# A change to a kernel

A Trainium2 kernel in Tile. Each change is traced through the code before it is run; then its result is given, and at the end why.

## The inputs

From the reference program:

~~~python
D_MODEL = 1024
BATCH = 1
SEQ = 1024
DEPTH = 1
HEAD_DIM = 64
NSA_HEADS = 8
NSA_KV = 2
NSA_REP = NSA_HEADS // NSA_KV
RWKV_HEADS = 8
NSA_WIDTH = NSA_HEADS * HEAD_DIM
RWKV_WIDTH = RWKV_HEADS * HEAD_DIM
MIX_WIDTH = NSA_WIDTH + RWKV_WIDTH
KV_WIDTH = NSA_KV * HEAD_DIM
ROPE_DIM = HEAD_DIM // 4
ROPE_THETA = 500000.0
CMP_BLOCK = 32
CMP_STRIDE = 16
CMP_HIDDEN = 256
SEL_BLOCK = 64
SEL_TOPK = 8
WINDOW = 512
Q_BLOCK = 128
DECAY_RANK = 64
ICLR_RANK = 64
RWKV_SHIFT_WIDTH = 3 * RWKV_WIDTH + DECAY_RANK + ICLR_RANK
IN_SIZES = (NSA_WIDTH, KV_WIDTH, KV_WIDTH, KV_WIDTH, KV_WIDTH, KV_WIDTH, KV_WIDTH,
            3 * NSA_HEADS, NSA_WIDTH, RWKV_SHIFT_WIDTH, RWKV_WIDTH)
IN_WIDTH = sum(IN_SIZES)
SCALE = HEAD_DIM ** -0.5
RMS_EPS = 1e-6
GN_EPS = 64e-5
NEG_INF = -1e30
FORCE_BONUS = 1e3
kernel_name = "hymba_nsa_rwkv7_hybrid"
_drawn_inputs = setup_inputs
def setup_inputs(seed: int = 0) -> dict:
    key = jax.random.key(seed)
    ks = jax.random.split(key, 24)
    f32 = jnp.float32
    def nrm(k, shape, scale):
        return jax.random.normal(k, shape, f32) * scale
    L = DEPTH
    return {
        "x": nrm(ks[0], (BATCH, SEQ, D_MODEL), 1.0),
        "norm_g": 1.0 + nrm(ks[1], (L, D_MODEL), 0.05),
        "w_in": nrm(ks[2], (L, D_MODEL, IN_WIDTH), D_MODEL ** -0.5),
        "cmp_pos_k": nrm(ks[3], (L, CMP_BLOCK, HEAD_DIM), 0.1),
        "cmp_w1_k": nrm(ks[4], (L, CMP_BLOCK * HEAD_DIM, CMP_HIDDEN), (CMP_BLOCK * HEAD_DIM) ** -0.5),
        "cmp_w2_k": nrm(ks[5], (L, CMP_HIDDEN, HEAD_DIM), CMP_HIDDEN ** -0.5),
        "cmp_pos_v": nrm(ks[6], (L, CMP_BLOCK, HEAD_DIM), 0.1),
        "cmp_w1_v": nrm(ks[7], (L, CMP_BLOCK * HEAD_DIM, CMP_HIDDEN), (CMP_BLOCK * HEAD_DIM) ** -0.5),
        "cmp_w2_v": nrm(ks[8], (L, CMP_HIDDEN, HEAD_DIM), CMP_HIDDEN ** -0.5),
        "shift_mu": jax.random.uniform(ks[9], (L, RWKV_SHIFT_WIDTH), f32),
        "decay_w0": jax.random.uniform(ks[10], (L, RWKV_WIDTH), f32, -4.0, 1.0),
        "decay_up": nrm(ks[11], (L, DECAY_RANK, RWKV_WIDTH), 0.1 * DECAY_RANK ** -0.5),
        "iclr_a0": nrm(ks[12], (L, RWKV_WIDTH), 0.5),
        "iclr_up": nrm(ks[13], (L, ICLR_RANK, RWKV_WIDTH), 0.5 * ICLR_RANK ** -0.5),
        "k_k": 0.85 + nrm(ks[14], (L, RWKV_WIDTH), 0.05),
        "k_a": 1.0 + nrm(ks[15], (L, RWKV_WIDTH), 0.05),
        "r_k": nrm(ks[16], (L, RWKV_WIDTH), 0.1),
        "gn_w": 1.0 + nrm(ks[17], (L, RWKV_WIDTH), 0.05),
        "gn_b": nrm(ks[18], (L, RWKV_WIDTH), 0.02),
        "w_out": nrm(ks[19], (L, MIX_WIDTH, D_MODEL), MIX_WIDTH ** -0.5),
        "final_g": 1.0 + nrm(ks[20], (D_MODEL,), 0.05),
    }
def setup_inputs(seed=0):
    import zlib
    import numpy as np
    out = dict(_drawn_inputs(seed))
    spreads = {}
    factors = {'cmp_pos_k': 8.0,
     'cmp_w1_k': 3.713,
     'cmp_w2_k': 3.753,
     'cmp_pos_v': 6.011,
     'decay_up': 8.0,
     'k_k': 6.378,
     'k_a': 2.952,
     'gn_w': 3.099,
     'gn_b': 7.681}
    for name, (base, spread) in spreads.items():
        noise = np.random.default_rng([zlib.crc32(name.encode()), seed]).standard_normal(out[name].shape)
        drawn = base * np.exp(spread * noise) if base else spread * noise
        out[name] = __import__('jax').numpy.asarray(drawn.astype(out[name].dtype))
    for name, factor in factors.items():
        out[name] = (out[name] * factor).astype(out[name].dtype)
    return out
~~~

## The kernel

This version passes the check below. Parts that the changes do not touch are left out, as marked.

~~~python
import math
from contextlib import ExitStack
import numpy as np
import concourse.bass as bass
import concourse.tile as tile
from concourse import mybir
from concourse.masks import make_identity
FT = mybir.dt.float32
FR = mybir.dt.float32r
BF = mybir.dt.bfloat16
I32 = mybir.dt.int32
AF = mybir.ActivationFunctionType
OP = mybir.AluOpType
AX = mybir.AxisListType
PSUM = bass.MemoryType.PSUM
DRAM = bass.MemoryType.DRAM
S = 1024
D = 1024
NEG = -1e30
C_Q, C_KC, C_VC, C_KS, C_VS, C_KW, C_VW, C_GL, C_GN, C_R = (
    0, 512, 640, 768, 896, 1024, 1152, 1280, 1304, 1816)
C_K, C_V, C_WD, C_GR = 2328, 2840, 3352, 3480
DECAY = math.exp(-0.5)
def shape_constants():
# ... lines 25 to 34 left out
    pair = np.tile(pair, (2, 1)).astype(f32)
# ... lines 36 to 61 left out
M_PAIR, M_ONES, M_CEN, M_LANE, M_END = 0, 128, 256, 384, 640
L_CM, L_IMP, L_END = 512, 1024, 1097
def trunk_kernel(ctx, tc, x, norm_g, w_in, cmp_pos_k, cmp_w1_k, cmp_w2_k, cmp_pos_v, cmp_w1_v,
# ... lines 65 to 67 left out
    V, A, G, T = nc.vector, nc.scalar, nc.gpsimd, nc.tensor
    def plain(a):
        return a.bitcast(FT) if a.dtype == FR else a
    def dma(o, i):
        return nc.sync.dma_start(plain(o), plain(i))
    def show(name, ap):
        if dbg and name in dbg:
            dma(dbg[name], ap)
    def pool(stack, name, side=None, space=None, bufs=1):
        kw = dict(name=name, bufs=bufs, reuse_waits="tile")
        if side:
            kw["side"] = side
        if space:
            kw["space"] = space
        return stack.enter_context(tc.tile_pool(**kw))
    const = ctx.enter_context(tc.tile_pool(name="const", bufs=1, side="left"))
    small = ctx.enter_context(tc.tile_pool(name="small", bufs=2, side="left"))
    dram = ctx.enter_context(tc.tile_pool(name="dram", bufs=1, space=DRAM))
# ... lines 86 to 88 left out
    def psJ(name="pj"):
        return jps.tile([128, 512], FT, tag="J", name=name, bufs=2)
    def st(dt=FT, name="st"):
        return pj.tile([128, 512], dt, tag="st", name=name, bufs=4)
    def mm(o, l, r, start=True, stop=True):
        return T.matmul(o, l, r, start=start, stop=stop)
    ident = const.tile([128, 128], FT, name="ident")
    make_identity(nc, ident)
    id2 = const.tile([128, 64], FT, name="id2")
    for e in range(2):
        G.tensor_copy(id2[e * 64:e * 64 + 64, :], ident[e * 64:e * 64 + 64, e * 64:e * 64 + 64])
    mi = pj.tile([128, M_LANE - M_ONES], FT, name="mi")
    ones2 = mi[:, 0:128]
    center = mi[:, 128:256]
    pair01 = pj.tile([128, 128], BF, name="pair01")
    rst = pj.tile([128, 512], BF, name="rst")
    G.memset(rst, 1.0)
    G.memset(rst.rearrange("p (c t) -> p c t", t=64)[:, :, 0:1], 0.0)
    cols = const.tile([128, 80], FT, name="cols")
    NP = 73
# ... lines 109 to 122 left out
    dv = const.tile([128, 13 + 4 * 4], FT, name="dv")
    def prepare_constants(prow):
        p = psJ("pcol")
        T.transpose(p[:, :NP], prow[:NP, :], ident[:NP, :NP])
        V.tensor_copy(cols[:, :NP], p[:, :NP])
        V.tensor_scalar(dv[:, 0:13], cols[:, 0:13], -1.0, 1.0, op0=OP.mult, op1=OP.add)
        V.tensor_scalar(dv[:, 13:21], cols[:, 13:21], 0.5, None, op0=OP.mult)
        V.tensor_scalar(dv[:, 21:25], cols[:, 25:29], -0.5, 1.0, op0=OP.mult, op1=OP.add)
        V.tensor_scalar(dv[:, 25:29], cols[:, 25:29], 0.5, None, op0=OP.mult)
    def mu(i):
        return cols[:, i:i + 1]
    def omm(i):
        return dv[:, i:i + 1]
    def hw0(f):
        return dv[:, 13 + f:14 + f]
    def ha0(f):
        return dv[:, 17 + f:18 + f]
    def kkc(f):
        return cols[:, 21 + f:22 + f]
    def ka1(f):
        return dv[:, 21 + f:22 + f]
    def ka2(f):
        return dv[:, 25 + f:26 + f]
    def rkc(f):
        return cols[:, 29 + f:30 + f]
    def gnw(f):
        return cols[:, 33 + f:34 + f]
    def gnb(f):
        return cols[:, 37 + f:38 + f]
    def rsqrt(pool, v, n, tag, wide=None):
        ii = pool.tile([128, n], I32, tag=tag + "i", name=tag + "i")
        y = pool.tile([128, n], FT, tag=tag + "y", name=tag + "y")
        a = pool.tile([128, n], FT, tag=tag + "a", name=tag + "a")
        V.tensor_scalar(ii, v.bitcast(I32), 1, None, op0=OP.arith_shift_right)
        if n == 1:
            hv = pool.tile([128, 1], FT, tag=tag + "h", name=tag + "h")
            V.tensor_scalar(hv, v, -0.5, None, op0=OP.mult)
        V.tensor_scalar(y.bitcast(I32), ii, -1.0, float(0x5F3759DF), op0=OP.mult, op1=OP.add)
        for i in range(3):
            if n == 1:
                V.scalar_tensor_tensor(a, y, hv, y, op0=OP.mult, op1=OP.mult)
            else:
                V.tensor_tensor(a, v, y, op=OP.mult)
                V.scalar_tensor_tensor(a, a, -0.5, y, op0=OP.mult, op1=OP.mult)
            if wide is None or i < 2:
                V.scalar_tensor_tensor(y, a, 1.5, y, op0=OP.add, op1=OP.mult)
            else:
                V.scalar_tensor_tensor(wide, a.unsqueeze(2).to_broadcast([128, n, 64]), 1.5,
                                       y.unsqueeze(2).to_broadcast([128, n, 64]),
                                       op0=OP.add, op1=OP.mult)
        return y
    dQ = dram.tile([512, S], FT, name="dQ")
    dU = dram.tile([128, 3, 512], FR, name="dU")
    dG = dram.tile([2, 40, S], FR, name="dG")
    dQH = dram.tile([512, S], FR, name="dQH")
    dQL = dram.tile([512, S], FR, name="dQL")
    dKHa, dKLa = dram.tile([256, S], FR, name="dKHa"), dram.tile([256, S], FR, name="dKLa")
    dKFa = dram.tile([256, S], FT, name="dKFa")
    dKH, dKL, dKF = ([t[b * 128:b * 128 + 128, :] for b in range(2)] for t in (dKHa, dKLa, dKFa))
    dKC = [dram.tile([128, S], FT, name=f"dKC{b}") for b in range(2)]
    dV = dram.tile([2, S, 128], FT, name="dV")
    dSG = dram.tile([4, 128, S], FT, name="dSG")
    dS = [dram.tile([128, 512], FT, name=f"dS{n}") for n in range(8)]
    dY = dram.tile([4, 128, S], FT, name="dY")
    dM = [dram.tile([4, 128, S], FT, name=f"dM{i}") for i in range(3)]
    dSR = dram.tile([4, 128, S], FT, name="dSR")
    hh = [pj.tile([128, 8, 512], FR, name=f"hh{i}") for i in range(2)]
    hl = [pj.tile([128, 8, 512], FR, name=f"hl{i}") for i in range(2)]
    wv = w_in.rearrange("l (k p) c -> p (l k) c", p=128)
    gt = const.tile([128, 8, 24], FT, name="gt")
    def start_stage():
        sp = pool(start_stack, "start", "right")
        sps = pool(start_stack, "startps", "right", PSUM)
        gb = sp.tile([128, D], FT, name="gb")
        xr = x.rearrange("b (n p) d -> (b n) p d", p=128)
        xts = [sp.tile([128, D], FT, name=f"x{t}") for t in range(8)]
        for c in (slice(0, 512), slice(512, D)):
            dma(xts[0][:, c], xr[0][:, c])
        dma(gb, norm_g.to_broadcast([128, D]))
        wh, wl = [], []
        raws = []
        for q in range(4):
            dma(xts[q + 1], xr[q + 1])
            raw = sp.tile([128, 2, 280], FT, name=f"vr{q}")
            for src, n, dst in ((C_VS, 128, 0), (C_VW, 152, 128)):
                dma(raw[:, :, dst:dst + n], wv[:, 2 * q:2 * q + 2, src:src + n])
            raws.append(raw)
        for t in range(5, 8):
            dma(xts[t], xr[t])
        prow = sp.tile([80, 128], FT, name="prow")
        ups = [sp.tile([128, 512], FT, name=f"up{i}") for i in range(2)]
        pair = sp.tile([128, 128], FT, name="pair")
        load_constants(prow, ups, pair)
        for raw in raws:
            h_ = sp.tile([128, 2, 280], FR, tag="vh", name="vh", bufs=4)
            l_ = sp.tile([128, 2, 280], FR, tag="vl", name="vl", bufs=4)
            A.activation(h_, raw, AF.Copy)
            G.tensor_tensor(l_, raw, h_.bitcast(FT), op=OP.subtract)
            for j in range(2):
                wh.append(h_[:, j, :])
                wl.append(l_[:, j, :])
        for t in range(8):
            xt = xts[t]
            h = sp.tile([128, D], FT, tag="h", name="h", bufs=3)
            ss = small.tile([128, 2], FT, tag="ss", name="ss", bufs=3)
            vv = small.tile([128, 1], FT, tag="vv", name="vv", bufs=3)
            parts = (slice(0, 512), slice(512, D)) if t == 0 else (slice(0, D),)
            for j, c in enumerate(parts):
                A.activation(h[:, c], xt[:, c], AF.Square, accum_out=ss[:, j:j + 1])
            V.tensor_scalar(vv, ss[:, 0:1], 1.0 / D, 1e-6, op0=OP.mult, op1=OP.add)
            if t == 0:
                V.scalar_tensor_tensor(vv, ss[:, 1:2], 1.0 / D, vv, op0=OP.mult, op1=OP.add)
            rs = rsqrt(small, vv, 1, "rs")
            for c in parts:
                V.scalar_tensor_tensor(h[:, c], xt[:, c], rs, gb[:, c], op0=OP.mult, op1=OP.mult)
            half, o = t // 4, slice((t % 4) * 128, (t % 4) * 128 + 128)
            p = sps.tile([128, 1024], FT, tag="ht", name="ht", bufs=2)
            for k in range(8):
                T.transpose(p[:, k * 128:(k + 1) * 128], h[:, k * 128:(k + 1) * 128], ident)
            pv = p.rearrange("p (k t) -> p k t", t=128)
            A.activation(hh[half][:, :, o], pv, AF.Copy)
            V.tensor_tensor(hl[half][:, :, o], pv, hh[half][:, :, o].bitcast(FT), op=OP.subtract)
        for t in range(8):
            half, o = t // 4, slice((t % 4) * 128, (t % 4) * 128 + 128)
            if t == 5:
                prepare_constants(prow)
                G.tensor_copy(pair01, pair)
            p = psJ("pv")
            for k in range(8):
                a, b = hh[half][:, k, o], hl[half][:, k, o]
                mm(p[:, :280], a, wh[k], start=(k == 0), stop=False)
                mm(p[:, :280], b, wh[k], start=False, stop=False)
                mm(p[:, :280], a, wl[k], start=False, stop=(k == 7))
            vs_ = st()
            A.activation(vs_[:, 0:256], p[:, 0:256], AF.Copy)
            dma(dV[:, t * 128:t * 128 + 128, :].rearrange("b t c -> t b c"),
                vs_[:, 0:256].rearrange("p (b c) -> p b c", b=2))
            A.activation(gt[:, t, :], p[:, 256:280], AF.Tanh, scale=0.5)
        V.tensor_scalar(gt, gt, 0.5, 0.5, op0=OP.mult, op1=OP.add)
        up = sp.tile([128, 3, 512], FR, name="up")
        for i in range(2):
            A.activation(up[:, i, :], ups[i], AF.Copy)
            r = slice(i * 64, i * 64 + 64)
            G.tensor_tensor(up[r, 2, :], ups[i][r], up[r, i, :].bitcast(FT), op=OP.subtract)
        dma(dU, up)
        ar_ = sp.tile([40, 2, S], FT, name="augr")
        dma(ar_, aug.rearrange("b p t -> p b t"))
        ag = sp.tile([40, 2, S], FR, name="aug")
        A.activation(ag, ar_, AF.Copy)
        dma(dG.rearrange("b p t -> p b t"), ag)
    def behind(later, earlier):
        if earlier is not None:
            tc.add_manual_dep(later.ins, earlier.ins.name,
                              mybir.DependencyInfo(mybir.DependencyClass.Sync,
                                                   mybir.DependencyReason.DATA), reason="buffer")
        return later
    class Group:
        def __init__(self, name, pieces, use):
            self.name, self.pieces, self.use, self.w = name, pieces, use, []
        def fetch(self, q, after=None):
            ks = slice(4 * q, 4 * q + 4)
            self.raw = pj.tile([128, 4, 128], FT, tag="wr", name=self.name + "r", bufs=1)
            for src, n, dst in self.pieces:
                behind(dma(self.raw[:, :, dst:dst + n], wv[:, ks, src:src + n]), after)
        def split(self, after=None):
            wh = pj.tile([128, 4, 128], FR, tag="wh", name=self.name + "h", bufs=3)
            wl = pj.tile([128, 4, 128], FR, tag="wl", name=self.name + "l", bufs=3)
            behind(A.activation(wh, self.raw, AF.Copy), after)
            self.w.append((wh, wl))
            return behind(V.tensor_tensor(wl, self.raw, wh.bitcast(FT), op=OP.subtract), after)
        def run(self):
            for half in range(2):
                p = psJ("p_" + self.name)
                for k in range(8):
                    wh, wl = (t[:, k % 4, :] for t in self.w[k // 4])
                    a, b = hh[half][:, k, :], hl[half][:, k, :]
                    yield mm(p, wh, a, start=(k == 0), stop=False)
                    yield mm(p, wl, a, start=False, stop=False)
                    ins = mm(p, wh, b, start=False, stop=(k == 7))
                    if k == 7:
                        self.use(p, half)
                    yield ins
    class Filler:
        def __init__(self, groups):
            self.groups, self.at, self.gen, self.i, self.cut = groups, -1, None, 0, None
        def weights(self, ins):
            if self.at + 1 == len(self.groups):
                return
            g = self.groups[self.at + 1]
            if self.i == 2:
                g.fetch(0, self.cut)
            elif self.i == 22:
                g.fetch(1, g.split(ins))
            elif self.i == 40:
                self.cut = g.split(ins)
        def step(self, n):
            while n and self.at < len(self.groups):
                if self.gen is None:
                    self.at += 1
                    if self.at == len(self.groups):
                        return
                    if self.at == 0:
                        for q in range(2):
                            self.groups[0].fetch(q)
                            self.cut = self.groups[0].split()
                    self.gen, self.i = self.groups[self.at].run(), 0
                try:
                    self.weights(next(self.gen))
                    self.i += 1
                    n -= 1
                except StopIteration:
                    self.gen = None
        def through(self, name):
            last = [g.name for g in self.groups].index(name)
            while self.at < last or (self.at == last and self.gen is not None):
                self.step(1)
    def shifted(i, outs):
        last = []
        def use(p, half):
            mt = pj.tile([128, 513], FT, tag="mt", name="mt", bufs=1)
            if half == 0:
                G.memset(mt[:, 0:1], 0.0)
            else:
                G.tensor_copy(mt[:, 0:1], last[0])
            A.activation(mt[:, 1:513], p, AF.Copy, scale=mu(i))
            if half == 0:
                last.append(small.tile([128, 1], FT, tag="last", name="last"))
                G.tensor_copy(last[0], mt[:, 512:513])
            V.scalar_tensor_tensor(outs[half], p, omm(i), mt[:, 0:512], op0=OP.mult, op1=OP.add)
        return use
    wS = pj.tile([128, S], FR, name="wS")
    aS = pj.tile([128, S], FR, name="aS")
    up_f = {}
    state = [None]
    HP = [slice(0, 64), slice(64, 128)]
    OP_ = [slice(64, 128), slice(0, 64)]
    def r2(name, bufs, shape=(128, 512), dt=FT):
        return rw.tile(list(shape), dt, tag=name, name=name, bufs=bufs)
    def e2(name, bufs, shape=(128, 512)):
        return re.tile(list(shape), FT, tag=name, name=name, bufs=bufs)
    def s2t():
        return e2("s2", 5)
    def psb1(tag, bufs=1):
        return lambda name: rps.tile([128, 512], FT, tag=tag, name=name, bufs=bufs)
    psE, psB, psN, psC, psY = psb1("E"), psb1("B", 2), psb1("N"), psb1("C"), psb1("Y")
    def v3(t, n=64):
        return t.rearrange("p (c t) -> p c t", t=n)
    FI = (slice(0, 256), slice(256, 512))
    def wkv_load(n, which=(0, 1, 2)):
        fp, qd = n // 4, n % 4
        ts_ = slice(qd * 256, qd * 256 + 256)
        rkv = U.setdefault(n, dict(rkv=[None] * 3))["rkv"]
        for i in which:
            rkv[i] = e2("mix" + "rkv"[i], 2)
            dma(rkv[i].rearrange("p (f t) -> p f t", f=2),
                dM[i].rearrange("f p t -> p f t")[:, 2 * fp:2 * fp + 2, ts_])
        if qd == 0 and 0 in which:
            up_f[fp] = rw.tile([128, 3, 256], FR, tag="up", name="up", bufs=1)
            dma(up_f[fp], dU[:, :, fp * 256:fp * 256 + 256])
    def wkv_elementwise(n):
        fp, qd = n // 4, n % 4
        r, k, _ = U[n]["rkv"]
        hs = slice(qd * 256, qd * 256 + 256)
        up = up_f[fp]
        sq = s2t()
        for fi in range(2):
            A.activation(sq[:, FI[fi]], k[:, FI[fi]], AF.Square, scale=kkc(2 * fp + fi))
        p = psE("pss")
        for c in range(4):
            mm(p[:, 2 * c:2 * c + 2], sq[:, c * 128:(c + 1) * 128], mi[:, 0:128:64])
        ss = small.tile([128, 8], FT, tag="kss", name="kss")
        V.tensor_scalar(ss, p[:, :8], 1e-24, None, op0=OP.max)
        yield
        rn = s2t()
        rsqrt(small, ss, 8, "krs", v3(rn))
        yield
        p = psE("pw")
        for fi in range(2):
            fs = slice(fi * 128, fi * 128 + 128)
            mm(p[:, FI[fi]], up[:, 0, fs], wS[:, hs], stop=False)
            mm(p[:, FI[fi]], up[0:64, 2, fs], wS[0:64, hs], start=False)
        cum = s2t()
        for fi in range(2):
            A.activation(cum[:, FI[fi]], p[:, FI[fi]], AF.Tanh, bias=hw0(2 * fp + fi), scale=0.5)
        V.tensor_scalar(cum, cum, -0.5 * DECAY, -0.5 * DECAY, op0=OP.mult, op1=OP.add)
        V.tensor_tensor_scan(cum, rst, cum, 0.0, op0=OP.mult, op1=OP.add)
        yield
        P = s2t()
        A.activation(P, cum, AF.Exp)
        iP = s2t()
        A.activation(iP, cum, AF.Exp, scale=-1.0)
        p = psE("pa_")
        for fi in range(2):
            fs = slice(fi * 128, fi * 128 + 128)
            mm(p[:, FI[fi]], up[:, 1, fs], aS[:, hs], stop=False)
            mm(p[:, FI[fi]], up[64:128, 2, fs], aS[64:128, hs], start=False)
        th = s2t()
        for fi in range(2):
            A.activation(th[:, FI[fi]], p[:, FI[fi]], AF.Tanh, bias=ha0(2 * fp + fi), scale=0.5)
        yield
        pn = psE("pn")
        for c in range(4):
            T.transpose(pn[:, c * 128:(c + 1) * 128], rn[:, c * 128:(c + 1) * 128], ident)
        kkn = s2t()
        for fi in range(2):
            V.scalar_tensor_tensor(kkn[:, FI[fi]], k[:, FI[fi]], kkc(2 * fp + fi), pn[:, FI[fi]],
                                   op0=OP.mult, op1=OP.mult)
# ... lines 430 to 447 left out
        PC = small.tile([128, 8], FT, tag="PC", name="PC", bufs=4)
# ... lines 449 to 461 left out
    def wkv_products(n):
# ... lines 463 to 466 left out
        dA = dram.tile([2, 2, 8, 32, 32], FT, tag="dA", name="dA", bufs=2)
        dT = dram.tile([2, 2, 8, 32, 32], FT, tag="dT", name="dT", bufs=2)
# ... lines 469 to 569 left out
    def wkv_chain(n):
# ... lines 571 to 573 left out
        py = psY("py")
        pairs = [(fi, e) for fi in range(2) for e in range(2)]
        for c in range(4):
            pc = psC("pc")
            pv = pc[:, 0:384].rearrange("p (f w) -> p f w", w=192)
            z = small.tile([128, 2, 64], FT, tag="z", name="z", bufs=1)
# ... lines 580 to 608 left out
            if c == 3:
                if n < 7:
                    sq, y = r2("nq", 1), r2("ny", 1)
                else:
                    sq = st(name="nsq")
                    y = pj.tile([128, 513], FT, tag="mt", name="ny7", bufs=1)[:, 0:512]
# ... lines 615 to 619 left out
    def wkv_norm(n):
# ... lines 621 to 626 left out
        vv = small.tile([128, 8], FT, tag="yss", name="yss")
# ... lines 628 to 647 left out
        yield
    def silu2(dst):
        def use(p, half):
            o = st(name="silu")
            A.activation(o, p, AF.Tanh, scale=0.5)
            V.scalar_tensor_tensor(o, o, 1.0, p, op0=OP.add, op1=OP.mult)
            dma(dst[:, half * 512:half * 512 + 512], o)
        return use
    def split_out(scale, dfull, dh, dl, rows0):
        def use(p, half):
            hs = slice(half * 512, half * 512 + 512)
            a, ah, al = st(FT, "spa"), st(FR, "sph"), st(FR, "spl")
            A.activation(a, p, AF.Copy, scale=scale)
            A.activation(ah, a, AF.Copy)
            V.tensor_tensor(al, a, ah.bitcast(FT), op=OP.subtract)
            dma(dfull[rows0:rows0 + 128, hs], a)
            dma(dh[rows0:rows0 + 128, hs], ah)
            dma(dl[rows0:rows0 + 128, hs], al)
        return use
    def rotate():
        ct, sn = c4([128, S], FT, "ropc"), c4([128, S], FT, "rops")
        sets = []
        for src, dh, dl in ((dQ, dQH, dQL), (dKFa, dKHa, dKLa)):
            v = src.rearrange("(h d) t -> h d t", d=64)
            n = v.shape[0] * 8
            a, w = c4([128, S], FT, "ropa"), c4([128, S], FT, "ropw")
# ... lines 674 to 676 left out
            for hf in range(2):
                rows = slice(hf * 64, hf * 64 + n)
                dma(a[rows], v[:, hf * 8:hf * 8 + 8, :])
                dma(w[rows], v[:, 8 - hf * 8:16 - hf * 8, :])
            sets.append((slice(0, 64 + n), n, a, w, dh, dl))
        for i, tb in enumerate((ct, sn)):
            for hf in range(2):
# ... lines 684 to 700 left out
    def compress(b, w1, w2):
        kc = []
        for g in range(2):
            k2 = c4([128, S], FT, "kc2")
            dma(k2[0:64, :], dKC[b][g * 64:g * 64 + 64, :])
            dma(k2[64:128, 0:1023], dKC[b][g * 64:g * 64 + 64, 1:1024])
            kc.append(k2.rearrange("p (b s) -> p s b", s=16))
        w1v = w1.rearrange("l (u p) c -> p (l u) c", p=128)
        w2t = cp.tile([128, 2, 64], FT, tag="w2", name="w2", bufs=1)
        dma(w2t, w2.rearrange("l (n p) d -> p (l n) d", p=128))
        s2 = cp.tile([128, 2, 126], FT, tag="cs2", name="cs2", bufs=1)
        def load(q):
            wt = c4([128, 4, 256], FT, "w1")
            dma(wt, w1v[:, q * 4:q * 4 + 4, :])
            return wt
        def pick(q):
            xt = cp.tile([128, 4, 2, 63], FT, tag="xc", name="xc", bufs=1)
            uh, o = q // 2, (q % 2) * 8
            pos = cols[:, 41 + 16 * b + 4 * q:45 + 16 * b + 4 * q]
            for g, en in enumerate((V, G)):
                en.tensor_tensor(xt[:, :, g, :], kc[g][:, o:o + 8:2, uh:uh + 63],
                                 pos.unsqueeze(2).to_broadcast([128, 4, 63]), op=OP.add)
            return xt
# ... lines 724 to 763 left out
    def load_keys(b):
        k1 = ka.tile([128, 2, S], FR, name=f"k1{b}")
        dma(k1[0:64], dKH[b].rearrange("(g d) t -> d g t", d=64))
        G.tensor_copy(k1[64:128], k1[0:64].bitcast(FT))
        k2 = ka.tile([104, 2, S], FR, name=f"k2{b}")
        dma(k2[0:64], dKL[b].rearrange("(g d) t -> d g t", d=64))
        dma(k2[64:104], dG[b].unsqueeze(1).to_broadcast([40, 2, S]))
        for g in range(2):
            K1[b, g], K2[b, g] = k1[:, g, :], k2[:, g, :]
    def load_values(b):
        t = ka.tile([128, 8, 128], FT, name=f"vt{b}")
        dma(t, dV[b].rearrange("(n p) c -> p n c", p=128))
        vt.append(t)
    def load_queries(i, n):
        L = {"n": n}
        qs = slice(i * 128, i * 128 + 128)
        hv = dQH.rearrange("(h d) t -> d h t", d=64)[:, :, qs]
        lv = dQL.rearrange("(h d) t -> d h t", d=64)[:, :, qs]
        L["qt"] = h2("qt", 1, (128, 4, 128))
        dma(L["qt"], dQ.rearrange("(r p) t -> p r t", p=128)[:, :, qs])
        L["q1"] = aq.tile([128, 8, 128], FR, tag="q1", name="q1", bufs=2)
        dma(L["q1"][0:64], hv)
        dma(L["q1"][64:128], lv)
        for b in range(2):
            L["q2", b] = aq.tile([104, 8, 128], FR, tag="q2", name="q2", bufs=3)
            if n == 0:
                G.tensor_copy(L["q2", b][0:64], L["q1"][0:64].bitcast(FT))
            else:
                dma(L["q2", b][0:64], hv)
        return L
    def compressed(i, L):
# ... lines 795 to 800 left out
        m8 = sm.tile([128, 8], FT, tag="m8", name="m8")
        s8 = p.rearrange("p (h c) -> p h c", c=64)
        V.tensor_reduce(m8, s8, axis=AX.X, op=OP.max)
        pe = h2("pc", 2, (128, 8, 64))
        V.tensor_tensor(pe, s8, m8.unsqueeze(2).to_broadcast([128, 8, 64]), op=OP.subtract)
        A.activation(pe, pe, AF.Exp)
        z8 = sm.tile([128, 8], FT, tag="z8", name="z8")
# ... lines 808 to 811 left out
        gv = gt[:, i, :].rearrange("p (h b) -> p h b", b=3)[:, :, 0]
        pw = h2("pc", 2, (128, 4, 2, 64))
        if i >= 4:
            V.tensor_tensor(pe, pe, z8.unsqueeze(2).to_broadcast([128, 8, 64]), op=OP.mult)
            sp = sm.tile([128, 2, 68], FT, tag="sp", name="sp")
# ... lines 817 to 821 left out
            im = sm.tile([128, 2, 16], FT, tag="im", name="im")
            hf_ = sm.tile([128, 2, 16], FT, tag="imh", name="imh")
# ... lines 824 to 829 left out
            for g in range(2):
                t8 = sm.tile([128, 8], FT, tag="t8", name="t8")
                V.max(t8, im[:, g, :])
                sl = sm.tile([128, 16], FT, tag="sl", name="sl")
# ... lines 834 to 837 left out
        else:
            pg = sm.tile([128, 8], FT, tag="pg", name="pg")
# ... lines 840 to 846 left out
        yield
        pct = h2("pc", 2)
        A.activation(pct, p, AF.Copy)
        p = psM("poc")
        for g in range(2):
            gs = slice(g * 64, g * 64 + 64)
            mm(p[gs, :], vc[gs, :], pct[gs, :])
        L["oc"] = h2("oc", 2)
        A.activation(L["oc"], p, AF.Copy)
        show(f"oc{i}", L["oc"])
        yield
    def span(i, b):
        return 0 if b == 0 else max(0, i - 4)
    def row_max(i, b, L):
        k0 = span(i, b)
        nk = i + 1 - k0
        edge = b == 1 and i >= 4
        lo = k0 + 1 if edge else k0
        q1 = L["q1"]
        bm = sm.tile([128, 8, 16], FT, tag="bm", name="bm")
        for g in range(2):
            for kt, mask in ((i, TRI),) + (((k0, EDGE),) if edge else ()):
                p = psS("pd")
                mm(p, identb, maskb[:, mask:mask + 1, :].to_broadcast([128, 4, 128]), stop=False)
                for r in range(4):
                    mm(p[:, r * 128:(r + 1) * 128], q1[:, g * 4 + r, :],
                       K1[b, g][:, kt * 128:(kt + 1) * 128], start=False, stop=(r == 3))
                j = 2 * (kt - k0)
                V.tensor_reduce(bm[:, g * 4:g * 4 + 4, j:j + 2],
                                p.rearrange("p (r b c) -> p r b c", b=2, c=64), axis=AX.X, op=OP.max)
                yield
        for c0 in range(lo, i, 4):
            w = min(4, i - c0)
            n = 4 // w
            for h0 in range(0, 8, n):
                p = psS("ps")
                for h in range(h0, h0 + n):
                    mm(p[:, (h - h0) * w * 128:(h - h0 + 1) * w * 128], q1[:, h, :],
                       K1[b, h // 4][:, c0 * 128:(c0 + w) * 128])
                j = 2 * (c0 - k0)
                V.tensor_reduce(bm[:, h0:h0 + n, j:j + 2 * w],
                                p[:, :n * w * 128].rearrange("p (h b c) -> p h b c", h=n, c=64),
                                axis=AX.X, op=OP.max)
                yield
        nm = nmt[b][L["n"] % 2]
        if b == 0 and i < 4:
            G.memset(nm[:, 64:96], 0.0)
        if b == 0 and i >= 4:
            for g in range(2):
                v = bm[:, g * 4:g * 4 + 4, :2 * nk]
                V.tensor_tensor(v, v, nm[:, 64 + 16 * g:64 + 16 * g + 2 * nk].unsqueeze(1)
                                .to_broadcast([128, 4, 2 * nk]), op=OP.add)
        V.tensor_reduce(nm[:, 96:104], bm[:, :, :2 * nk], axis=AX.X, op=OP.max, negate=True)
        p = psM("pnm")
        T.transpose(p[:104, :128], nm, ident)
        V.tensor_tensor(L["q2", b][64:104], p[64:104, None, :128].to_broadcast([40, 8, 128]),
                        rowsel[64:104, :].unsqueeze(2).to_broadcast([40, 8, 128]), op=OP.mult)
        yield
    def row_max_pieces(i, b):
        k0 = span(i, b)
        edge = b == 1 and i >= 4
        n = 4 if edge else 2
        for c0 in range(k0 + 1 if edge else k0, i, 4):
            n += 8 // (4 // min(4, i - c0))
        return n + 1
    class Branch:
        def __init__(self, i, b, L):
            self.i, self.b, self.L = i, b, L
            self.k0 = span(i, b)
            self.nk = i + 1 - self.k0
            self.pr, self.acc, self.po = {}, None, None
        def scores(self, kt):
            i, b, L = self.i, self.b, self.L
            w = slice((self.k0 + kt) * 128, (self.k0 + kt + 1) * 128)
            mask = TRI_T if kt == self.nk - 1 else EDGE_T if b == 1 and i >= 4 and kt == 0 else None
            pr = self.pr[kt] = h2("prob", 3, (128, 1024))
            for g in range(2):
                gh = slice(g * 4, g * 4 + 4)
# ... lines 925 to 946 left out
        def finish(self):
            i, b, L = self.i, self.b, self.L
            zz = sm.tile([128, 2, 4], FT, tag="zz", name="zz")
# ... lines 950 to 956 left out
            rr = sm.tile([128, 4, 2], FT, tag="rr", name="rr")
# ... lines 958 to 985 left out
    def load_w_out():
        wn = w_out.rearrange("l (n x) c -> (l n) x c", x=512)
        for half in range(2):
            hs = slice(half * 512, half * 512 + 512)
            for k in (4, 5, 6, 7, 0, 1, 2, 3):
                raw = f4([128, D], FT, "wor")[:, 0:512]
                if k < 4:
                    for g in range(2):
                        r0 = g * 256 + k * 64
                        behind(dma(raw[g * 64:g * 64 + 64, :], wn[0, r0:r0 + 64, hs]), last_exp[0])
                else:
                    behind(dma(raw, wn[1, (k - 4) * 128:(k - 3) * 128, hs]), last_exp[0])
                if half == 0:
                    wo_h[k], wo_l[k] = w4([128, D], FR, "woh"), w4([128, D], FR, "wol")
                A.activation(wo_h[k][:, hs], raw, AF.Copy)
                G.tensor_tensor(wo_l[k][:, hs], raw, wo_h[k][:, hs].bitcast(FT), op=OP.subtract)
                yield
    xr = x.rearrange("b (n p) d -> (b n) p d", p=128)
    orr = out.rearrange("b (n p) d -> (b n) p d", p=128)
    mix = {}
    def split_mix(i, k0, src):
        mh, ml = mix[i]
        A.activation(mh[:, k0:k0 + 4, :], src, AF.Copy)
        V.tensor_tensor(ml[:, k0:k0 + 4, :], src, mh[:, k0:k0 + 4, :].bitcast(FT), op=OP.subtract)
    def mix_rwkv(i):
        qs = slice(i * 128, i * 128 + 128)
        mix[i] = [at.tile([128, 8, 128], FR, tag=n, name=n, bufs=2) for n in ("mh", "ml")]
        yr, sr = a2("yr", 1, (128, 4, 128)), a2("sg", 2, (128, 4, 128))
        dma(yr, dY.rearrange("f p t -> p f t")[:, :, qs])
        dma(sr, dSR.rearrange("f p t -> p f t")[:, :, qs])
        G.tensor_tensor(yr, yr, sr, op=OP.mult)
        A.activation(yr, yr, AF.Copy, scale=0.5)
        split_mix(i, 4, yr)
    def output(i, tags=(0, 0)):
# ... lines 1020 to 1022 left out
        ss = sm.tile([128, 2], FT, tag="oss", name="oss")
# ... lines 1024 to 1037 left out
        vv = sm.tile([128, 1], FT, tag="ovv", name="ovv")
# ... lines 1039 to 1053 left out
    def g_rkv(f, i):
        ts = [None, None]
        sh = shifted(i * 4 + f, ts)
        def use(p, half):
            t = ts[half] = st(name="mix")
            sh(p, half)
            dma(dM[i][f, :, half * 512:half * 512 + 512], t)
        return Group("rkv"[i] + str(f), [((C_R, C_K, C_V)[i] + f * 128, 128, 0)], use)
# ... lines 1062 to 1064 left out
        def use(p, half):
            t = ts[half] = st()
            sh(p, half)
            hs = slice(half * 512, half * 512 + 512)
            lo = st(FR)
            A.activation(t[0:64], t[0:64], AF.Tanh)
            for r, o, d in ((HP[0], HP[1], wS), (HP[1], HP[0], aS)):
                A.activation(d[r, hs], t[r], AF.Copy)
                V.tensor_tensor(lo[r], t[r], d[r, hs].bitcast(FT), op=OP.subtract)
                dma(d[o, hs], lo[r])
        return Group("wda", [(C_WD, 128, 0)], use)
    def g_gr(f):
        return Group(f"gr{f}", [(C_GR + f * 128, 128, 0)], silu2(dSR[f]))
    def g_kc(b):
        def use(p, half):
            a = st(name="kca")
            A.activation(a, p, AF.Copy)
            dma(dKC[b][:, half * 512:half * 512 + 512], a)
        return Group(f"kc{b}", [((C_KC, C_VC)[b], 128, 0)], use)
    def g_k(b):
        return Group(("ks", "kw")[b], [((C_KS, C_KW)[b], 128, 0)], split_out(1.0, dKF[b], dKH[b], dKL[b], 0))
    def g_q(r):
        return Group(f"q{r}", [(C_Q + r * 128, 128, 0)], split_out(0.125, dQ, dQH, dQL, r * 128))
    def g_gn(r):
        return Group(f"gn{r}", [(C_GN + r * 64, 64, 0), (C_GN + 256 + r * 64, 64, 64)], silu2(dSG[r]))
    groups = ([g_wda()] + [g_rkv(f, i) for f in range(4) for i in range(3)] + [g_kc(0), g_kc(1)]
              + [g_k(0), g_k(1)] + [g_q(r) for r in range(4)] + [g_gn(r) for r in range(4)]
              + [g_gr(r) for r in range(4)])
    groups = {g.name: g for g in groups}
    filler = Filler([groups[n] for n in
                     ("wda k0 k1 r0 r1 v0 v1 r2 k2 r3 k3 v2 v3 kc0 kc1 ks kw q0 q1 q2 q3 "
                      "gn1 gn0 gn2 gn3 gr0 gr1 gr2 gr3").split()])
    U = {}
    gate = {}
    def piece(gen):
        with ExitStack() as s_:
            s_.enter_context(tc.high_priority(offset=100000))
            for ins in gate.values():
                s_.enter_context(tc.issue_after(ins.ins))
            return next(gen, None)
    def whole(gen):
        with tc.high_priority(offset=100000):
            for _ in gen:
                pass
    def weave(n, sides, quota):
        chain = wkv_chain(n)
        for j in range(12):
            with tc.high_priority(offset=200000):
                next(chain)
            filler.step(quota // 2)
            for gen in sides.get(j, ()):
                piece(gen)
            filler.step(quota - quota // 2)
        whole(chain)
    TRI, EDGE, TRI_T, EDGE_T = range(4)
    maskb = const.tile([128, 4, 128], BF, name="maskb")
    cmb = const.tile([128, 8, 64], BF, name="cmb")
    kcD = const.tile([128, 2, 2, 64], FT, name="kcD")
    vc = const.tile([128, 64], FT, name="vc")
    cmp_stack = ExitStack()
    def c4(shape, dt, name):
        return cp.tile(shape, dt, tag="c4", name=name, bufs=6)
    def load_masks():
        for h, (m, src) in enumerate(((maskb.rearrange("p a b -> p (a b)"), 0),
                                      (cmb.rearrange("p a b -> p (a b)"), L_CM))):
            lc = st(name="lc")
            dma(lc, late[:, src:src + 512])
            G.tensor_copy(m, lc)
    def open_keys():
        nonlocal cp
        elem_stack.close()
        cp = pool(cmp_stack, "cp", "right")
    cp = None
    filler.through("r1")
    for n in range(2):
        wkv_load(n, (0, 1))
    elem = wkv_elementwise(0)
    for _ in range(7):
        piece(elem)
    whole(wkv_products(0))
    filler.through("v1")
    for n in range(2):
        wkv_load(n, (2,))
    whole(elem)
    whole(wkv_values(0))
    filler.through("r2")
    whole(wkv_elementwise(1))
    filler.through("k2")
    prod = wkv_products(1)
    whole(prod)
    filler.through("r3")
    whole(wkv_inverse(0))
    filler.through("k3")
    load_masks()
    E = mybir.EngineType
    with tc.manual_schedule(engines={E.PE, E.Pool}):
        keys = []
        nxt_elem = wkv_load(2) or wkv_elementwise(2)
        def call(f):
            f()
            yield
        for n in range(8):
            sides = {}
            def side(gen, *steps):
                for j in steps:
                    sides.setdefault(j, []).append(gen)
            elem = nxt_elem
            if n < 7:
                side(wkv_values(n + 1), 0, 1)
                inv = wkv_inverse(n + 1)
            if n < 6:
                side(elem, *((0, 1, 2, 3, 3, 4, 5, 8) if n == 0 else (0, 1, 2, 3, 4, 5, 8)))
            if 0 < n < 7:
                side(prod, 0, 1, 2, 3, 4, 5)
            if n > 0:
                side(wkv_norm(n - 1), 0, 2, 4)
            if n < 6:
                prod = wkv_products(n + 2)
                side(prod, 6, 7, 7, 10, 11)
            if n < 5:
                def ahead(n=n):
                    if n == 1:
                        filler.through("v3")
                    wkv_load(n + 3)
                nxt_elem = wkv_elementwise(n + 3)
                side(call(ahead), 2)
                side(nxt_elem, 11)
            if n < 7:
                side(inv, 9, 10, 11)
            if n == 6:
                side(call(open_keys), 1)
                def begin(gen):
                    keys.append(gen)
                    next(gen)
                def nxt(k, *steps):
                    for j in steps:
                        side(call(lambda: next(keys[k])), j)
                side(call(lambda: (filler.through("q3"), begin(rotate()))), 1)
                nxt(0, 6, 7, 8, 9)
                side(call(lambda: begin(compress(0, cmp_w1_k, cmp_w2_k))), 9)
            if n == 7:
                nxt(1, 0, 1, 2, 3, 4, 5)
                side(call(lambda: begin(compress(1, cmp_w1_v, cmp_w2_v))), 3)
                nxt(2, 6, 7, 8, 9, 10, 11)
            weave(n, sides, (7, 7, 7, 8, 8, 8, 7, 7)[n])
        for g in keys:
            assert next(g, None) is None
        norm = wkv_norm(7)
        next(norm)
        next(norm)
    cmp_stack.close()
    rwkv_stack.close()
    ka = pool(ctx, "ka", "right")
    sm = pool(ctx, "sm", "right", bufs=2)
    ps = pool(ctx, "ps2", "right", PSUM)
    def psb(tag, bufs):
        return lambda name: ps.tile([128, 512], FT, tag=tag, name=name, bufs=bufs)
    psT, psS, psM = psb("T", 2), psb("S", 2), psb("M", 2)
    PEQ = {mybir.EngineType.PE}
    nmt = [[ka.tile([128, 104], FT, name=f"nm{b}{j}") for j in range(2)] for b in range(2)]
    for b in range(2):
        for j in range(2):
            G.memset(nmt[b][j][:, 0:96], 0.0)
    identb = ka.tile([128, 128], BF, name="identb")
    V.tensor_copy(identb, ident)
    ones64 = ka.tile([128, 64], FT, name="ones64")
    G.memset(ones64, 1.0)
    keep = ka.tile([128, L_END - L_IMP], FT, name="keep")
    impb, row31, rowsel = keep[:, 0:64], keep[:, 64:65], keep[:, 65:73]
    aq_stack = ExitStack()
    aq = pool(aq_stack, "aq", "right")
    def h2(name, bufs, shape=(128, 512)):
        return aq.tile(list(shape), FT, tag=name, name=name, bufs=bufs)
    TILES = (1, 5, 4, 3, 6, 2, 7, 0)
    with tc.manual_schedule(engines=PEQ):
        L = load_queries(TILES[0], 0)
        dma(keep, late[:, L_IMP:])
        load_keys(0)
        load_keys(1)
        L1 = load_queries(TILES[1], 1)
        comp, rm0, rm1 = compressed(TILES[0], L), row_max(TILES[0], 0, L), row_max(TILES[0], 1, L)
        com1 = compressed(TILES[1], L1)
        filler.step(26)
        for gen, n in ((norm, 10), (comp, 10), (rm0, 5), (rm0, 5), (comp, 5), (rm0, 5), (rm0, 5),
                       (comp, 5), (rm1, 5), (com1, 5), (rm1, 5), (rm1, 5), (rm1, 5), (rm0, 8),
                       (com1, 5), (rm1, 5), (com1, 10)):
            next(gen)
            filler.step(n)
            if gen is comp and n == 5 and not vt:
                load_values(0)
                load_values(1)
        for gen in (norm, comp, rm0, rm1, com1):
            assert next(gen, None) is None
        filler.through("gr3")
    proj_stack.close()
    at = pool(ctx, "at", "left")
    pso = pool(ctx, "pso", "left", PSUM)
    def psO(name):
        return pso.tile([128, 512], FT, tag="O", name=name, bufs=1)
    def psP(name):
        return pso.tile([128, 512], FT, tag="P", name=name, bufs=1)
    def a2(name, bufs, shape=(128, 512)):
        return at.tile(list(shape), FT, tag=name, name=name, bufs=bufs)
    def f4(shape, dt, name):
        return at.tile(shape, dt, tag="f4", name=name, bufs=2)
    def w4(shape, dt, name):
        return at.tile(shape, dt, tag="w4", name=name, bufs=16)
    fg = a2("fg", 1, (128, D))
    dma(fg, final_g.unsqueeze(0).to_broadcast([128, D]))
    outs = [output(i, (0, n > 5)) for n, i in enumerate(TILES)]
    class Side:
        def __init__(self):
            self.pieces = []
        def add(self, gen, n, start=0.0, stop=1.0):
            for k in range(n):
                self.pieces.append((start + (stop - start) * (k + 0.5) / n, len(self.pieces), gen))
        def at(self, gen, steps, nk):
            for k in steps:
                self.pieces.append((min(0.95, k / nk), len(self.pieces), gen))
        def emit(self, upto):
            self.pieces.sort(key=lambda x: x[:2])
            while self.pieces and self.pieces[0][0] <= upto:
                next(self.pieces.pop(0)[2], None)
    late_values = []
    def run(br, side):
        for kt in range(br.nk):
            br.scores(kt)
            late_values.append((br, kt))
            side.emit((kt + 0.6) / br.nk)
            if len(late_values) > 1:
                u, k = late_values.pop(0)
                u.values(k)
            side.emit((kt + 1) / br.nk)
    before = None
    wout = load_w_out()
    with tc.manual_schedule(engines=PEQ):
        for n, i in enumerate(TILES):
            if n == 7:
                L1 = None
            elif n:
                j = TILES[n + 1]
                L1 = load_queries(j, n + 1)
            else:
                j = TILES[1]
            for b in range(2):
                side = Side()
                br = Branch(i, b, L)
                if before is not None:
                    side.at(before.finish(), (1.2, 1.6, 3.0) if br.nk > 1 else (0.61, 0.61, 0.95), br.nk)
                if b == 0:
                    if n:
                        side.add(row_max(i, 1, L), row_max_pieces(i, 1), 0.0, 0.8)
                    if 0 < n < 7:
                        side.add(compressed(j, L1), 3, 0.0, 0.9)
                elif n < 7:
                    side.add(row_max(j, 0, L1), row_max_pieces(j, 0), 0.0, 0.8)
                if (n, b) in ((0, 1), (1, 0), (1, 1), (2, 0)):
                    side.add(wout, (2 if n == 0 else 4 if n == 1 else 6), 0.0, 0.8)
                if n > 1:
                    side.add(outs[n - 2], 8, 0.0 if br.nk > 1 else 0.3)
                if b == 0 and n:
                    mix_rwkv(TILES[n - 1])
                if b == 1 and n == 7:
                    mix_rwkv(i)
                run(br, side)
                before = br
            L = L1
        u, k = late_values.pop(0)
        u.values(k)
        fin = before.finish()
        for m, o in enumerate(outs[6:]):
            for k, _ in enumerate(o):
                if m == 0 and k in (4, 6, 12):
                    next(fin)
    aq_stack.close()
_INS = ['x', 'norm_g', 'w_in', 'cmp_pos_k', 'cmp_w1_k', 'cmp_w2_k', 'cmp_pos_v', 'cmp_w1_v',
        'cmp_w2_v', 'shift_mu', 'decay_w0', 'decay_up', 'iclr_a0', 'iclr_up', 'k_k', 'k_a', 'r_k',
        'gn_w', 'gn_b', 'w_out', 'final_g']
_CONST = ['rope', 'misc', 'late', 'aug']
_OUTS = [((1, 1024, 1024), 'float32')]
def kernel(**inputs):
    import concourse.bacc as _bacc
    from concourse.bass_utils import run_bass_kernel_spmd as _run
    nc = _bacc.Bacc("TRN2", target_bir_lowering=False, num_devices=1)
    arrays, args = {}, []
    given = {**{n: inputs[n] for n in _INS}, **shape_constants()}
    for name in _INS + _CONST:
        a = np.ascontiguousarray(given[name])
        arrays[f"in_{name}_dram"] = a
        args.append(nc.dram_tensor(f"in_{name}_dram", a.shape, mybir.dt.from_np(a.dtype),
                                   kind="ExternalInput").ap())
    for i, (shape, dtype) in enumerate(_OUTS):
        dt = mybir.dt.from_np(np.dtype(dtype))
        args.append(nc.dram_tensor(f"out_{i}_dram", shape, dt, kind="ExternalOutput").ap())
    with tile.TileContext(nc, schedule_with_timeline_sim=True) as tc:
        with ExitStack() as ctx:
            trunk_kernel(ctx, tc, *args)
    r = _run(nc, [arrays], core_ids=[0])
    return r.results[0]["out_0_dram"]
~~~

## The check

Each version is built for the chip and then run in the instruction-level simulator with its race detector on. The run must end, and the outputs must be finite and agree with the reference within bounds. A version can fail by a data race, a semaphore race, a deadlock, NaN or inf, wrong values, a read of memory that it has not written, or a refusal by the build. The simulator fills memory that was never written with NaN and refuses most reads of bytes that still belong to an earlier tile. Tile gives a tile its slot at its first write; tiles of one tag take their slots in the order in which the code first writes them, while other ready work may be reordered; a deadlock over slots is found when the kernel is built.

## Change 1, to the kernel above

~~~diff
--- before.py
+++ after.py
@@ -279,7 +279,17 @@
     class Group:
         def __init__(self, name, pieces, use):
             self.name, self.pieces, self.use, self.w = name, pieces, use, []
+            self.early = []
+        def fetch_all(self, place):
+            for q in range(2):
+                t = place[:, q * 512:(q + 1) * 512].rearrange("p (k c) -> p k c", c=128)
+                for src, n, dst in self.pieces:
+                    dma(t[:, :, dst:dst + n], wv[:, 4 * q:4 * q + 4, src:src + n])
+                self.early.append(t)
         def fetch(self, q, after=None):
+            if self.early:
+                self.raw = self.early[q]
+                return
             ks = slice(4 * q, 4 * q + 4)
             self.raw = pj.tile([128, 4, 128], FT, tag="wr", name=self.name + "r", bufs=1)
             for src, n, dst in self.pieces:
@@ -1237,23 +1247,25 @@
         return aq.tile(list(shape), FT, tag=name, name=name, bufs=bufs)
     TILES = (1, 5, 4, 3, 6, 2, 7, 0)
     with tc.manual_schedule(engines=PEQ):
+        for name in ("gr2", "gr3"):
+            groups[name].fetch_all(h2("prob", 3, (128, 1024)))
         L = load_queries(TILES[0], 0)
         dma(keep, late[:, L_IMP:])
         load_keys(0)
         load_keys(1)
         L1 = load_queries(TILES[1], 1)
         comp, rm0, rm1 = compressed(TILES[0], L), row_max(TILES[0], 0, L), row_max(TILES[0], 1, L)
-        com1 = compressed(TILES[1], L1)
+        com1, rm2 = compressed(TILES[1], L1), row_max(TILES[1], 0, L1)
         filler.step(26)
         for gen, n in ((norm, 10), (comp, 10), (rm0, 5), (rm0, 5), (comp, 5), (rm0, 5), (rm0, 5),
                        (comp, 5), (rm1, 5), (com1, 5), (rm1, 5), (rm1, 5), (rm1, 5), (rm0, 8),
-                       (com1, 5), (rm1, 5), (com1, 10)):
+                       (com1, 4), (rm1, 4), (com1, 4)) + ((rm2, 3),) * 13:
             next(gen)
             filler.step(n)
             if gen is comp and n == 5 and not vt:
                 load_values(0)
                 load_values(1)
-        for gen in (norm, comp, rm0, rm1, com1):
+        for gen in (norm, comp, rm0, rm1, com1, rm2):
             assert next(gen, None) is None
         filler.through("gr3")
     proj_stack.close()
@@ -1316,7 +1328,7 @@
                         side.add(row_max(i, 1, L), row_max_pieces(i, 1), 0.0, 0.8)
                     if 0 < n < 7:
                         side.add(compressed(j, L1), 3, 0.0, 0.9)
-                elif n < 7:
+                elif 0 < n < 7:
                     side.add(row_max(j, 0, L1), row_max_pieces(j, 0), 0.0, 0.8)
                 if (n, b) in ((0, 1), (1, 0), (1, 1), (2, 0)):
                     side.add(wout, (2 if n == 0 else 4 if n == 1 else 6), 0.0, 0.8)
~~~

### Trace

1. Hunks in order.
 - `Group.__init__`: adds the list `early`. `fetch_all(place)` cuts a [128,1024] tile into two [128,4,128] fp32 views and issues one DMA per piece into each.
 - `Group.fetch`: with `early` filled, it sets `self.raw` to a view and skips both the `wr` tile and the `after` dependency.
 - Before `load_queries`: two `h2("prob", 3, (128, 1024))` tiles (4 KiB per partition each) are filled for `gr2` and `gr3`.
 - `rm2 = row_max(TILES[1], 0, L1)`, i.e. row_max(5, 0), is created. Filler quotas change and 13 `rm2` pieces are added. The closing assert covers `rm2`.
 - In the branch loop, `elif n < 7` becomes `elif 0 < n < 7`, so the side copy of that row_max at n=0, b=1 goes.

2. Had the filler already fetched gr2 when `fetch_all` runs? Each group has 2*8*3 = 48 steps. The list holds 29 groups: k3 is index 10, gr0 is 25, gr3 is 28. After `through("k3")` the weaves take 12*(7+7+7+8+8+8+7+7) = 708 steps. At n=1, j=2, 84+14+3 = 101 steps have passed, beyond the 96 that end v3. At n=6, j=1 there are 550 steps, past q3, which ends at 480. Neither `through` adds steps. 708 = 14*48+36, so gr0 stands at step 36. gr1 has been fetched twice and split once. gr2's `fetch(0)` comes at step 2 of gr1, 14 steps later, so both groups take the early path from their first fetch.

3. Does `split` see the right half? For gr2 during gr1: i=2 sets `raw = early[0]`. At i=22, `g.fetch(1, g.split(ins))` evaluates the split first, on `early[0]`, then sets `early[1]`. At i=40 the split reads `early[1]`. gr3 during gr2 does the same. `run` indexes `self.w[k // 4]` as q0, q1, so the contraction order holds. Both views are [128,4,128] fp32, as the `wr` tile was.

4. Are all the bytes written? gr groups have one piece, `(C_GR + f * 128, 128, 0)`, so each DMA fills columns 0 to 127 of all four k rows. q=0 covers 0:512 and q=1 covers 512:1024. The destination steps partitions through dim 0 only, and HBM to SBUF issued from sync with no cast is an ordinary HWDGE load. The views come from the pool tile, so Tile puts a semaphore between these DMAs and the split reads.

5. What waits vanish with the skipped `after`? Those dependencies held the refill of the single `wr` buffer behind its readers. The early halves have separate bytes, each written once before use, so no refill needs holding. The split's own `behind(..., after)` remains.

6. Can the `wh`/`wl` slots (3) jam? The first split of the next group takes the third slot. The second, at i=40, needs the current q0 slot, whose last matmul is step 24+11 = 35. That order is unchanged, and earlier raw data adds no wait.

7. Does holding two `prob` slots block a later tile? The printed next user is `Branch.scores`, `h2("prob", 3, (128, 1024))`. Its first tile gets the third slot. The next needs gr2's slot, read last by the split at gr1's step 40, and the following one gr3's, read last at gr2's step 40. Both splits are written before `proj_stack.close()`, ahead of every branch. No cycle forms. The bodies of `compressed` and `scores` are partly left out, and nothing printed shows another use of that tag.

8. Space: the tag, shape and bufs match the existing declaration, so the pool's total does not grow. `prob` is now live beside `pj`, inside `aq`, which was already open beside `pj`. An exact sum cannot be formed with the left-out tiles. `prob` may lie over bytes of the closed rwkv pools, whose tile releases Tile waits on.

9. Does the count 13 match? row_max(5,0): no edge, so 2 diagonal yields; c0=0, w=4, n=1 gives 8; c0=4, w=1, n=4 gives 2; the transpose gives 1. Total 13, agreeing with `row_max_pieces` (2+8+2+1). The fourteenth `next` returns None, so the assert holds.

10. Are rm2's inputs ready? `nmt[0][1][:, 64:96]` must carry the selection for i=5. That comes from com1, whose exact lines are left out; com1's three pieces all precede the first `rm2`, matching the three given by `side.add(compressed(j, L1), 3, ...)`. The columns were also zeroed by the memset. K1[0,g], `maskb`, `identb`, `rowsel` and L1's `q1` are written earlier in the code.

11. Does rm2's write to `L1["q2", 0]` meet the three q2 slots? Tiles in order: L b0, L b1, L1 b0, L1 b1. L1 b0 is the third and holds a slot. Only L1 b1 waits, for Branch(1,0), and rm2 never touches it. rm2 uses b=0.

12. `bm` has two slots: rm0, rm1, then rm2. rm0 has 2+2+1 = 5 pieces and its fifth is `(rm0, 8)`, ahead of rm2; its last reader of `bm` needs no later PE work. The psS and psM slots release through Vector reads of earlier PE output. No bank is shared by two live tiles.

13. Filler end: 12 steps of gr0 plus 144 leave 156. Quotas give 26+83+12 = 121, then 13*3 = 39. The 35 remaining run out in the twelfth `rm2` turn. `step` then returns at `self.at == len(self.groups)`, and the `through("gr3")` loop is false with at=29. At gr3, `weights` returns because no next group exists.

14. Removed side at n=0, b=1: nothing else supplied Branch(5,0) with its q2 rows, and rm2 now writes them before the branch loop. For n≥1 the call remains with its own j. `wout` at (0,1) still follows Branch(1,0).

15. Weighing: no fault was followed to a failure. The riskiest new access is the DMA into `prob`, closed by slot release after the gr2/gr3 splits, which precede every branch. Next is rm2's `q2` write, closed by its being the third tile of three. What remains uncertain is the left-out allocation detail. The forecast is a pass.

Verdict before the run: it passes the check (chance of passing: 87 in 100).

### Result

The version passed the check. It also gave the right result on a Trainium2 chip.

## Why change 1 passed

A near version read memory that it had not written, or went out of bounds:

~~~text
RuntimeError: Attempt to read data for sbuf tensor q2_6525 (id: 801) accessed memory that's potentially conflicting with
  - ar_5181 (line 370, 
~~~

From that version to this one:

~~~diff
--- before.py
+++ after.py
@@ -1260,5 +1260,5 @@
         for gen, n in ((norm, 10), (comp, 10), (rm0, 5), (rm0, 5), (comp, 5), (rm0, 5), (rm0, 5),
                        (comp, 5), (rm1, 5), (com1, 5), (rm1, 5), (rm1, 5), (rm1, 5), (rm0, 8),
-                       (com1, 4), (rm1, 4), (com1, 4)) + ((rm2, 3),) * 11:
+                       (com1, 4), (rm1, 4), (com1, 4)) + ((rm2, 3),) * 13:
             next(gen)
             filler.step(n)
~~~

The easiest place to break is the count of `rm2` turns. `row_max(5, 0)` yields 2 (diagonal) + 8 (`c0=0`, `w=4`) + 2 (`c0=4`, `w=1`) + 1 = 13 times. Only the thirteenth turn runs the transpose and the `V.tensor_tensor(L["q2", b][64:104], ...)` write. `load_queries` fills only rows 0:64 of that tile, and `elif 0 < n < 7` removed the only other supplier for Branch(5, 0). So `((rm2, 3),) * 13` keeps it right.

The near version had 11 turns. The closing `assert next(gen, None) is None` does not catch this: `row_max` uses bare `yield`, which also returns None. The assert merely ran a twelfth piece and passed. The thirteenth never ran, so rows 64:104 kept the bytes of an earlier tile. The message fits: a read of `q2` found bytes of `ar`. It names neither the rows nor the tile's branch, so rows 64:104 of L1's `b=0` tile are the likely place; the reading lines in `scores` are left out.

The deciding rule comes from the code (a generator stopped early leaves its last writes undone) and from the check's refusal of bytes that belong to an earlier tile. The `prob` reuse is ordered by the splits, which precede every branch.

The trace in hindsight. The forecast was right; steps 9 and 14 decided it, with 13 turns and the removed supplier.

Step 2's "gr0 stands at step 36" is false. `through("k3")` ends in a `step(1)` that meets StopIteration and then takes one step of v2, so gr0 stands at 37. Step 13's "12 steps of gr0 plus 144 leave 156" is therefore 11 and 155, and "The 35 remaining" is 34; they still run out in the twelfth `rm2` turn. Step 2's "14 steps later" was also counted from 36 (12 + 2); from 37 it is 11 + 2 = 13 steps before the one that fetches gr2, and both groups still take the early path.

Step 12's "release through Vector reads" is not true of every psM tile: `A.activation(L["oc"], p, AF.Copy)` reads the `poc` tile on the Scalar engine. That read needs no later PE work either, so the conclusion stands.

Step 9 did not notice that the assert also passes on an unfinished generator. Steps 7 and 10 rested partly on left-out lines of `scores` and `compressed`. The pass in the simulator and on the chip settles the doubts on `prob` and the space for these inputs.

To carry over. When a change drives a generator by a fixed number of turns, count its yields up to the one that runs its last write, and check whether a closing `next(gen, None) is None` can tell a bare `yield` from the end.
